# A change to a kernel

A Trainium2 kernel in Tile. Each change is traced through the code before it is run; then its result is given, and at the end why.

## The inputs

From the reference program:

~~~python
D_MODEL = 1024
BATCH = 1
SEQ = 256
DEPTH = 1
MEM_LEN = 256
POOL_WIDTH = D_MODEL // 2
POOL_WINDOWS = (2, 4, 8, 16)
POOL_GROUP = POOL_WIDTH // len(POOL_WINDOWS)
ATTN_WIDTH = D_MODEL - POOL_WIDTH
ATTN_HEAD_DIM = 64
ATTN_HEADS = ATTN_WIDTH // ATTN_HEAD_DIM
IN_WIDTH = POOL_WIDTH + 3 * ATTN_WIDTH
MOBA_BLOCK = 256
MOBA_TOPK = 3
Q_CHUNK = 16
XATTN_HEADS = 4
XATTN_HEAD_DIM = D_MODEL // XATTN_HEADS
D_FF = -(-8 * D_MODEL // (3 * 256)) * 256
DEEPNORM_ALPHA = (2.0 * DEPTH) ** 0.25
DEEPNORM_BETA = (8.0 * DEPTH) ** -0.25
LN_EPS = 1e-5
kernel_name = "hymba_pool_moba_deepnorm_layer"
_drawn_inputs = setup_inputs
def setup_inputs(seed: int = 0) -> dict:
    key = jax.random.key(seed)
    ks = jax.random.split(key, 20)
    f32 = jnp.float32
    nrm = lambda k, shape, s: jax.random.normal(k, shape, f32) * s
    L, D = DEPTH, D_MODEL
    return {
        "x": nrm(ks[0], (BATCH, SEQ, D), 1.0),
        "mem": nrm(ks[1], (BATCH, MEM_LEN, D), 1.0),
        "w_in": nrm(ks[2], (L, D, IN_WIDTH), D ** -0.5),
        "w_pool": nrm(ks[3], (L, len(POOL_WINDOWS), POOL_GROUP, POOL_GROUP), POOL_GROUP ** -0.5),
        "pool_scale": 1.0 + nrm(ks[4], (L, POOL_WIDTH), 0.02),
        "w_out": nrm(ks[5], (L, D, D), D ** -0.5 * DEEPNORM_BETA),
        "ln1_g": 1.0 + nrm(ks[6], (L, D), 0.02),
        "ln1_b": nrm(ks[7], (L, D), 0.02),
        "w_xq": nrm(ks[8], (L, D, D), D ** -0.5),
        "w_xkv": nrm(ks[9], (L, D, 2 * D), D ** -0.5),
        "w_xo": nrm(ks[10], (L, D, D), D ** -0.5 * DEEPNORM_BETA),
        "ln2_g": 1.0 + nrm(ks[11], (L, D), 0.02),
        "ln2_b": nrm(ks[12], (L, D), 0.02),
        "w_gate": nrm(ks[13], (L, D, D_FF), D ** -0.5),
        "w_up": nrm(ks[14], (L, D, D_FF), D ** -0.5),
        "w_down": nrm(ks[15], (L, D_FF, D), D_FF ** -0.5 * DEEPNORM_BETA),
        "ln3_g": 1.0 + nrm(ks[16], (L, D), 0.02),
        "ln3_b": nrm(ks[17], (L, D), 0.02),
    }
def setup_inputs(seed=0):
    import zlib
    import numpy as np
    out = dict(_drawn_inputs(seed))
    spreads = {}
    factors = {'pool_scale': 8.0,
     'ln1_b': 2.761,
     'ln2_g': 2.728,
     'ln2_b': 2.769,
     'ln3_g': 2.861,
     'ln3_b': 2.874}
    for name, (base, spread) in spreads.items():
        noise = np.random.default_rng([zlib.crc32(name.encode()), seed]).standard_normal(out[name].shape)
        drawn = base * np.exp(spread * noise) if base else spread * noise
        out[name] = __import__('jax').numpy.asarray(drawn.astype(out[name].dtype))
    for name, factor in factors.items():
        out[name] = (out[name] * factor).astype(out[name].dtype)
    return out
~~~

## The kernel

This version passes the check below. Parts that the changes do not touch are left out, as marked.

~~~python
# ... lines 1 to 4 stand in the diff
from concourse.masks import make_identity
from concourse._compat import with_exitstack
F32 = mybir.dt.float32
F32R = mybir.dt.float32r
AF = mybir.ActivationFunctionType
OP = mybir.AluOpType
AX = mybir.AxisListType
P = 128
D = 1024
S = 256
T = S // P
KD = D // P
CW = 256
# ... lines 18 to 21 left out
NFC = DFF // CW
WINDOWS = (2, 4, 8, 16)
PADW = 16
ALPHA = 2.0 ** 0.25
EPS = 1e-5
NEG = -3.0e38
RAW_BUFS, W_BUFS, LATE_BUFS = 7, 8, 1
A8_BUFS = 11
# ... lines 30 to 35 stand in the diff
LAST = DOWN[-2:]
ALL = slice(None)
CUT = 640
def r32(t):
    return t.bitcast(F32)
class Stream:
    def __init__(self, nc, raw_pool, pool):
        self.nc, self.raw_pool, self.pool = nc, raw_pool, pool
        self.fourth, self.held_raw = {}, {}
        self.src, self.raws, self.tiles, self.homes = [], [], [], []
        self.loads, self.splits = {}, {}
        self.used, self.held = 0, True
        self.pace, self.asked = 1, 0
        self.cuts, self.casts = {}, {}
        self.late, self.ahead = None, W_BUFS
    def add(self, src, parts=2):
        n = src.shape[1] // parts
        first = len(self.src)
        self.src += [src[:, i * n:(i + 1) * n, :] for i in range(parts)]
        return range(first, len(self.src))
    def add_fourth(self, src, of):
        number = len(self.src)
        self.src.append(src)
        self.fourth[number] = of
        self.held_raw[of] = number
        return number
    def before(self, number, load):
        self.loads.setdefault(number, []).append(load)
# ... lines 64 to 74 left out
                raw = self.raw_pool.tile(self.shape(i), F32, tag="raw", name=f"w{i}r")
# ... lines 76 to 86 left out
        self.late, self.ahead = (len(self.tiles), pool), W_BUFS + LATE_BUFS + 1
    def fetch_ahead(self):
        while len(self.raws) < len(self.src):
            i, done = len(self.raws), len(self.tiles)
            waiting = [j for j in range(len(self.homes), i)
# ... lines 92 to 95 left out
    def prepare(self, upto, eng=None):
        nc = self.nc
        while len(self.tiles) < min(upto, len(self.src)):
            i = len(self.tiles)
            src = self.src[i]
            for split in self.splits.pop(i, []):
                split()
            self.fetch(i + 1, nc.sync)
            raw = self.raws[i]
            shape = self.shape(i)
            pool = self.pool
            tags = [{"tag": "hi"}, {"tag": "lo"}]
            if self.late and (i - self.late[0]) % self.ahead < LATE_BUFS:
                pool = self.late[1]
            elif self.late and (i - self.late[0]) % self.ahead == LATE_BUFS:
                pool, tags = self.spare, [{"tag": "pair", "bufs": 3}] * 2
            hi = pool.tile(shape, F32R, name=f"w{i}h", **tags[0])
            lo = pool.tile(shape, F32R, name=f"w{i}l", **tags[1])
            for group in self.casts.get(i, [[slice(None)]]):
                for s in group:
                    nc.scalar.copy(hi[:, :, s], raw[:, :, s])
                if i + 1 in self.fourth:
                    self.fetch(i + 2, nc.sync)
                    nxt = self.raws[i + 1]
                    nc.vector.tensor_add(nxt[:, 0], self.raws[self.fourth[i + 1]][:, 0], nxt[:, 1])
                s = slice(group[0].start, group[-1].stop)
                (eng or nc.vector).tensor_sub(lo[:, :, s], raw[:, :, s], r32(hi[:, :, s]))
            self.tiles.append((hi, lo))
            self.fetch_ahead()
# ... lines 125 to 127 left out
    def get(self, numbers, k):
        n = self.src[numbers[0]].shape[1]
        self.prepare(numbers[k // n] + 1)
        self.asked += 1
        if not self.held and self.asked % self.pace == 0:
            self.prepare(min(self.used + self.ahead, len(self.tiles) + 1))
        return self.parts_of(numbers, k)
    def parts_of(self, numbers, k):
        n = self.src[numbers[0]].shape[1]
        hi, lo = self.tiles[numbers[k // n]]
        return hi[:, k % n, :], lo[:, k % n, :]
    def rows(self, numbers):
        return sum(self.src[i].shape[1] for i in numbers)
    def done(self, numbers, k):
        n = self.src[numbers[0]].shape[1]
        if k % n == n - 1:
            self.used += 1
# ... lines 145 to 151 stand in the diff
    dram = ctx.enter_context(tc.tile_pool(name="dram", bufs=1, space=bass.MemoryType.DRAM))
    rp = ctx.enter_context(tc.tile_pool(name="raw", bufs=RAW_BUFS, side="right"))
    wp = ctx.enter_context(tc.tile_pool(name="weights", bufs=W_BUFS))
    ap = ctx.enter_context(tc.tile_pool(name="acts", bufs=A8_BUFS))
    sp = ctx.enter_context(tc.tile_pool(name="small", bufs=3))
    pa = ctx.enter_context(tc.tile_pool(name="pacc", bufs=4, space=bass.MemoryType.PSUM))
    pb = ctx.enter_context(tc.tile_pool(name="pmisc", bufs=4, space=bass.MemoryType.PSUM))
    ctx.enter_context(tc.manual_schedule())
    early = ctx.enter_context(ExitStack())
    ep = early.enter_context(tc.tile_pool(name="early", bufs=1))
    def a8(name, dt=F32):
        return ap.tile([P, KD, S], dt, tag="a8", name=name)
    def bank(name):
        return pb.tile([P, 512], F32, tag="b", name=name)
    def accbank(name):
        return pa.tile([P, 512], F32, tag="acc", name=name)
    ws = Stream(nc, rp, wp)
    ws.spare = sp
    def cols(w, c):
        return ws.add(w[c])
    def rows(w, k0, c0, nk=1, width=D):
        return ws.add(w[k0 * P:(k0 + nk) * P, c0:c0 + width].rearrange("(k p) n -> p k n", p=P), 1)
# ... lines 174 to 183 left out
    c_v = [ws.add(block(w_qkv, (KD + i) * P * 1024, (2, 512)), 1) for i in range(KD // 2)]
    ws.cuts[0] = [(slice(0, 256), nc.scalar), (slice(256, 512), nc.scalar)]
    ws.casts[0] = [[slice(0, 128), slice(128, 256)], [slice(256, 512)]]
    c_u = [cols(w_u, c) for c in range(2)]
    c_xk = [cols(w_xk, c) for c in range(4)]
    mix_z = dram.tile([P, 2, len(MIXED), 512], F32, name="mix_z")
    mix_w = dram.tile([P, len(MIXED), 512], F32, name="mix_w")
    c_mix = [{}, {}]
    for j in range(len(MIXED)):
        c_mix[j]["y"] = ws.add(w_mix[:, 0:2, j, :], 1)[0]
        c_mix[j]["z"] = ws.add(mix_z[:, :, j, :], 1)[0]
    c_mix[0]["o"] = ws.add(w_mix[:, 3, :, :], 1)[0]
    for j in range(len(MIXED)):
        c_mix[j]["w"] = ws.add_fourth(mix_w[:, j:j + 1, :], c_mix[j]["y"])
# ... lines 198 to 204 stand in the diff
    c_dn = {}
    for j, c in enumerate(SUMMED):
        add = {"y": lambda: ws.add(w_sum[:, 0:2, j, :], 1)[0],
               "o": lambda: ws.add(w_sum[:, 3, j:min(j + 2, len(SUMMED)), :], 1)[0],
               "w": lambda: ws.add_fourth(sum_w[:, j:j + 1, :], c_dn[c]["y"]),
               "z": lambda: ws.add(sum_z[:, :, j, :], 1)[0]}
        c_dn[c] = {}
        for what in "ozyw" if c == SUMMED[-1] else "yowz" if j % 2 == 0 else "ywz":
            c_dn[c][what] = add[what]()
    for c in LAST:
        c_dn[c] = [ws.add(w_down[k * P:(k + 1) * P, :].rearrange("(k p) n -> p k n", p=P), 1)[0]
                   for k in (2 * c, 2 * c + 1)]
    xt = ap.tile([P, T, D], F32, tag="a8", name="xt")
    class Both:
        def __init__(self, name):
            self.tiles = [ap.tile([P, KD // 2, 2, S], F32R, tag="a8", name=f"{name}{i}") for i in range(2)]
        def parts(self, k, n, ts=ALL):
            t, j = self.tiles[k // 4], k % 4
            return t[:, j:j + n, 0, ts], t[:, j:j + n, 1, ts]
        def pair(self, k, ts=ALL):
            t, j = self.tiles[k // 4], k % 4
            return t[:, j, 0, ts], t[:, j, 1, ts]
        def both(self, k):
# ... lines 228 to 234 stand in the diff
    ws.homes += [home[1][:, 0:1, :], home[1][:, 1:2, :], home[1][:, 2:4, :]]
    def load_xt(k, n=2):
        nc.sync.dma_start(xr[:, k:k + n, :], block(x_t, k * P * S, (n, S)))
# ... lines 238 to 246 stand in the diff
    psc = pool_w[:, 4 * P:]
    def load_pool():
        nc.sync.dma_start(pool_w, w_pool)
    gb, gbs = {}, {}
    def load_norm(tag, i, v):
        def load():
            if i not in gbs:
                gbs[i] = ap.tile([P, 2, D], F32, tag="a8", name=f"gb{i}")
# ... lines 255 to 261 stand in the diff
        nc.sync.dma_start(mix_z, w_mix[:, 1:3])
        nc.sync.dma_start(mix_w, w_mix[:, 1])
    def load_first():
        gbs[1] = ap.tile([P, 2, D], F32, tag="a8", name="gb1")
# ... lines 266 to 274 stand in the diff
    def begin_sums(i):
        js = slice(i * THIRD, (i + 1) * THIRD)
        nc.sync.dma_start(sum_z[:, :, js], w_sum[:, 1:3, js])
    def begin_second(i):
        js = slice(i * THIRD, (i + 1) * THIRD)
        nc.sync.dma_start(sum_w[:, js], w_sum[:, 1, js])
    for i, c in enumerate((1, 2, 8)):
        ws.before(c_gu[c][0], lambda i=i: begin_sums(i))
        ws.before(c_gu[c][2], lambda i=i: begin_second(i))
    def add_to(dst, src):
        nc.gpsimd.dma_start(dst, src, accum_op=OP.add, max_dma_last_dim=8192)
    def add_quarters(i):
        js = slice(i * THIRD, (i + 1) * THIRD)
        add_to(sum_z[:, :, js], w_sum[:, 2:4, js])
        add_to(sum_w[:, js], sum_z[:, 1, js])
    ident = cp.tile([P, P], F32, name="ident")
# ... lines 291 to 307 left out
    def three(ps, w, y, start, stop, part=False):
        (wa, wb), (ya, yb) = w, y
        nc.tensor.matmul(ps, wa, ya, start=start, stop=False, skip_group_check=part)
        nc.tensor.matmul(ps, wa, yb, start=False, stop=False, skip_group_check=part)
        nc.tensor.matmul(ps, wb, ya, start=False, stop=stop, skip_group_check=part)
    def pair(hl, *ix):
        return hl[0][ix], hl[1][ix]
    def proj_both(pss, numbers, yT, group=KD):
        for k0 in range(0, KD, group):
            for k in range(k0, k0 + group):
                hi, _ = ws.get(numbers, k)
# ... lines 319 to 322 left out
            for k in range(k0, k0 + group):
                _, lo = ws.parts_of(numbers, k)
# ... lines 325 to 331 left out
    def proj_n(pss, numbers, yT, last=True):
# ... lines 333 to 338 left out
    def proj_rows(acc, chunks, get, pieces, first, last, free, again=False):
        last_k = sum(ws.rows(numbers) for numbers in chunks) - 1
        k0 = 0
        for numbers in chunks:
            nk = ws.rows(numbers)
            for t in sorted({piece[0] for piece in pieces}):
                for j in range(nk):
                    k = k0 + j
                    y = pair(get(k), ALL, slice(t * P, (t + 1) * P))
                    hi, lo = ws.get(numbers, j)
                    for piece in pieces:
                        if piece[0] == t:
                            s = slice(*piece[1:])
                            three(acc[piece], y, (hi[:, s], lo[:, s]), first and k == 0, last and k == last_k,
                                  again)
                    if free and t == pieces[-1][0]:
                        ws.done(numbers, j)
                    yield
            k0 += nk
    def run(gen, n=None):
        while n is None or n > 0:
            if next(gen, gen) is gen:
                return False
            n = None if n is None else n - 1
        return True
    def split(h, l, ps):
        nc.scalar.copy(h, ps)
        nc.vector.tensor_sub(l, ps, r32(h))
    def split_scaled(h, l, ps, scale):
        nc.scalar.mul(h, ps, scale)
        nc.vector.scalar_tensor_tensor(l, ps, scale, r32(h), op0=OP.mult, op1=OP.subtract)
    def transpose_tok(dst, tok, t, k0):
        ps = bank("tp")
        for k in range(4):
# ... lines 373 to 378 stand in the diff
        ps = bank("busy")
        spark = nc.const_aps.tensor(0.0, [P, P], F32)
        for _ in range(n):
            nc.tensor.matmul(ps[:, :P], spark, spark, start=True, stop=True)
    qk = [(accbank if i < 4 else bank)(f"pqk{i}") for i in range(8)]
    def keep_qk(i):
        dst, ps = qkT[:, i, :], qk[i]
        if i < 4:
            nc.scalar.mul(dst, ps[:, S:], HD ** -0.5)
            nc.vector.scalar_tensor_tensor(dst, ps[:, :S], HD ** -0.5, dst, op0=OP.mult, op1=OP.add)
        else:
            nc.scalar.copy(dst, ps[:, S:])
            nc.vector.tensor_add(dst, ps[:, :S], dst)
    def product_qk(k):
        x_hi, x_lo = xT.pair(k)
        first, last = k == 0, k == KD - 1
# ... lines 395 to 431 left out
        ws.before_split(c_qk[k][0], lambda k=k: split_xt(k))
# ... lines 433 to 449 left out
    ws.held = False
    for k in range(KD):
        ws.held = k >= 6
        product_qk(k)
    ws.held = False
    def exps(dst, src, mx, sign=1.0):
        sm = sp.tile([P, 2], F32, name="sm", bufs=6)
        for j in range(2):
            nc.scalar.activation(dst[:, j, :], src[:, j, :], AF.Exp, bias=mx[:, j:j + 1], scale=sign,
                                 accum_out=sm[:, j:j + 1])
        return sm
    def scaled(dst, sm):
        nc.vector.reciprocal(sm, sm)
        for j in range(2):
            nc.vector.tensor_scalar(dst[:, j, :], dst[:, j, :], sm[:, j:j + 1], None, op0=OP.mult)
    def negmax(src):
        mx = sp.tile([P, 2], F32, name="mx", bufs=6)
        nc.vector.tensor_reduce(mx, src, op=OP.max, axis=AX.X, negate=True)
        return mx
    probs = {}
    def scores(hq, t):
# ... lines 471 to 479 left out
        for j in range(2):
            pr = sp.tile([P, 2, S], F32, name="pr", bufs=PR_BUFS)[:, :, :w]
# ... lines 482 to 487 left out
        for pr, sm in todo:
            scaled(pr, sm)
    cT = ap.tile([P, 2, 4, S], F32R, tag="a8", name="cT")
    forms = ap.tile([P, len(MIXED), 8, P], F32, tag="a8", name="forms")
    pts, mixed = {}, {}
# ... lines 493 to 497 left out
    def add_forms(q, eng=nc.vector):
        eng.tensor_sub(q[..., 4:6, :], q[..., 0:2, :], q[..., 1:4:2, :])
        eng.tensor_sub(q[..., 6, :], q[..., 5, :], q[..., 0, :])
        eng.tensor_add(q[..., 7, :], q[..., 2, :], q[..., 6, :])
    def mix_forms(i):
        t = ap.tile([P, 2, 8, P], F32R, tag="a8", name=f"mix{i}")
        mixed[i] = t[:, 0], t[:, 1]
# ... lines 505 to 519 left out
    def attend(hp):
        s0, s1 = pts[hp]
        po = bank("po")
# ... lines 523 to 527 left out
        hi, lo = home_of(4 + hp)
# ... lines 529 to 545 left out
    def mix_pool(g):
        pm = bank("pm")
        nc.tensor.matmul(pm[:, :S], pool_w[:, g * P:(g + 1) * P], upad[:, g, PADW:], start=True, stop=True)
        hi, lo = home_of(g)
# ... lines 550 to 553 left out
    def do_v():
        pieces = [(t, 0, 512) for t in range(T)]
        acc = {piece: accbank("pv") for piece in pieces}
        yield from proj_rows(acc, c_v, xT.pair, pieces, True, True, True)
        for piece in pieces:
# ... lines 559 to 572 left out
        for f, ps in enumerate(pss):
            nc.scalar.copy(hi[:, f], ps[:, :S])
        for f, ps in enumerate(pss):
            nc.vector.tensor_sub(left[:, f], ps[:, :S], r32(hi[:, f]))
        for f, ps in enumerate(pss):
            nc.vector.tensor_add(lo[:, f], ps[:, S:], left[:, f])
    def do_xk():
        for c in range(4):
            pss = [accbank("pxk") for _ in range(2)]
            yield from proj_both(pss, c_xk[c], mT, KD if c else 4)
            left = sp.tile([P, 2, S], F32, name="xkl", tag="pr", bufs=PR_BUFS)
            split_both(*[y[:, 2 * c:2 * c + 2, :] for y in xkT], left, pss)
    v, u, xk = do_v(), do_u(), do_xk()
    ws.pace = 3
# ... lines 587 to 607 left out
    ws.held = True
# ... lines 609 to 611 left out
    ws.held = False
# ... lines 613 to 619 left out
    ws.pace = 2
# ... lines 621 to 626 left out
    for i in range(len(MIXED)):
        mix_forms(i)
    run(xk)
    ws.pace = 1
    early.close()
    late = ctx.enter_context(tc.tile_pool(name="late", bufs=LATE_BUFS))
    rows_of = {}
# ... lines 634 to 640 stand in the diff
            self.st = sp.tile([P, 4, 6], F32, name="st")
            self.n = 0
        def add(self, c0, c1, acc):
            self.sum(c0, c1, acc)
            self.measure(c0, c1)
        def sum(self, c0, c1, acc):
            s = slice(c0, c1)
            nc.vector.scalar_tensor_tensor(self.r[:, s], self.tok[:, s], ALPHA, acc, op0=OP.mult, op1=OP.add)
        def measure(self, c0, c1, src=None):
            nc.vector.bn_stats(self.st[:, self.n, :], self.r[:, c0:c1] if src is None else src)
            if self.n == 0:
                squares = self.st[:, 0, 2:3]
                nc.vector.tensor_scalar(squares, squares, EPS * D, None, op0=OP.add)
            self.n += 1
        def stats(self):
            self.mv = sp.tile([P, 2], F32, name="mv")
            nc.vector.bn_aggr(self.mv, self.st[:, :self.n, :])
            self.rs = sp.tile([P, 1], F32, name="rs")
            nc.gpsimd.tensor_tensor(self.rs, self.mv[:, 1:2], mhalf, op=OP.pow)
        def centre(self, c0, c1, src=None):
            s = slice(c0, c1)
            r = self.r[:, s]
            nc.vector.scalar_tensor_tensor(r, r if src is None else src, self.mv[:, 0:1], gb["g", self.i][:, s],
                                           op0=OP.subtract, op1=OP.mult)
        def scale(self, c0, c1):
            s = slice(c0, c1)
            nc.vector.scalar_tensor_tensor(self.dst[:, s], self.r[:, s], self.rs, gb["b", self.i][:, s],
                                           op0=OP.mult, op1=OP.add)
        def scale_rows(self, c0, c1):
            s = slice(c0, c1)
            nc.scalar.activation(self.dst[:, s], self.r[:, s], AF.Copy, bias=0.0, scale=self.rs)
# ... lines 672 to 677 stand in the diff
                self.centre(*half)
            for half in HALVES:
# ... lines 680 to 701 stand in the diff
                return got
    h1 = ap.tile([P, T, D], F32, tag="a8", name="h1")
# ... lines 704 to 719 stand in the diff
            ws.next()
    class Shared:
        def __init__(self, norms, m):
            self.norms, self.m = norms, m
            self.sums = [sp.tile([P, 512], F32, name=name, tag="pr", bufs=PR_BUFS) for name in ("m1", "u2", "u3")]
        def residual(self, t, half, y):
            norm, s = self.norms[t], slice(*half)
            nc.vector.scalar_tensor_tensor(norm.r[:, s], norm.tok[:, s], ALPHA, y, op0=OP.mult, op1=OP.add)
        def combine(self, *rows):
            m, (m1, u2, u3) = self.m, self.sums
            lower, upper = HALVES
            if 0 in rows:
                nc.scalar.copy(m1, m[1])
                self.residual(0, lower, m[1])
                nc.vector.tensor_add(u2, m[6], m1)
                self.residual(0, upper, m[5])
            if 1 in rows:
                nc.vector.tensor_add(u3, m[7], u2)
                self.residual(1, upper, m[5])
            for t in rows:
                r = self.norms[t].r[:, slice(*upper)]
                nc.vector.tensor_sub(r, r, (u2, u3)[t])
            if 1 in rows:
# ... lines 743 to 759 stand in the diff
        shared.combine(t)
        for half in HALVES:
            add(norm, *half, until(mix)[1])
            norm.measure(*half)
        if t == 0:
            norm.stats()
            for half in HALVES:
                norm.centre(*half)
# ... lines 768 to 773 stand in the diff
        ws.next()
    norm.finish()
    h1T = Both("h1T")
    xv = [ap.tile([P, T, D], F32R, tag="a8", name=f"xv{i}") for i in range(2)]
    def do_xv():
        acc = {piece: accbank("xv") for piece in PIECES}
        yield from proj_rows(acc, c_xv, mT.pair,
                             PIECES, True, True, True)
        for t, c0, c1 in PIECES:
            split(xv[0][:, t, c0:c1], xv[1][:, t, c0:c1], acc[t, c0, c1])
    gv = do_xv()
    run(gv, 8)
    for t in range(T):
        for k0 in (0, 4):
# ... lines 788 to 794 stand in the diff
        yield from proj_both(pss, c_xq[h], h1T)
        xqT[h] = hi, lo = [sp.tile([P, 2, S], F32R, name=f"xq{i}", tag="pr", bufs=PR_BUFS) for i in range(2)]
        left = sp.tile([P, 2, S], F32, name="xql", tag="pr", bufs=PR_BUFS)
        for f, ps in enumerate(pss):
            nc.scalar.mul(hi[:, f], ps[:, :S], 256 ** -0.5)
            nc.vector.scalar_tensor_tensor(left[:, f], ps[:, :S], 256 ** -0.5, r32(hi[:, f]),
# ... lines 801 to 808 stand in the diff
        for n, (t, kk, q, k) in enumerate(order):
# ... lines 810 to 832 stand in the diff
    xscores(0)
    run(xq[1])
    run(xq[2], 3)
    xprobs_t(0)
# ... lines 837 to 878 stand in the diff
        if c in SUMMED:
            t = (late if c == 8 else ap).tile([P, 2, 8, P], F32R, tag="a8", name=f"g{c}")
            gT[c] = t[:, 0], t[:, 1]
            return
        if not shared:
            shared.append(ap.tile([P, 2, 8, P], F32R, tag="a8", name="go"))
        j = LAST.index(c)
        gT[c] = tuple(shared[0][:, n, 4 * j:4 * j + 4] for n in range(2))
    def gated_pair(c, k, t):
        return pair(gT[c], ALL, 2 * k + t)
    sg0 = sp.tile([P, T, CW], F32, name="sg", tag="pr", bufs=PR_BUFS)
    def gated_row(t, ps):
        sg = sg0[:, t, :]
        nc.scalar.activation(sg, ps[:, :CW], AF.Silu, bias=0.0, scale=1.0)
# ... lines 893 to 900 left out
    class Gated:
        def __init__(self, c, pss):
            self.c, self.pss = c, pss
            self.forms = sp.tile([P, 8, P], F32, name="sq", tag="pair", bufs=3)
            gate = self.forms[:, 0:4].rearrange("p (f t) s -> p f (t s)", f=2)
            self.sums = [gate, sp.tile([P, 2, S], F32, name="sg", tag="pr", bufs=PR_BUFS)]
        def add(self):
            for i, y in enumerate(self.sums):
                for f in range(2):
                    ps = self.pss[2 * i + f]
                    nc.scalar.copy(y[:, f, :], ps[:, S:])
                    nc.vector.tensor_add(y[:, f, :], ps[:, :S], y[:, f, :])
        def multiply(self):
            gate, up = self.sums
            nc.scalar.activation(gate, gate, AF.Silu, bias=0.0, scale=1.0)
            nc.vector.tensor_mul(gate, gate, up)
        def split(self):
            gated_parts(self.c)
            hi, lo = gT[self.c]
            q, n = self.forms, 4
            if self.c in SUMMED:
                n = 8
                add_forms(q)
            split(hi[:, :n], lo[:, :n], q[:, :n])
# ... lines 925 to 938 stand in the diff
            ws.widen(late)
            for i in range(2):
                add_quarters(i)
        if c == 7:
            add_quarters(2)
        gu = proj_both(pss, c_gu[c], h2T, KD if c < NFC - 3 else 4)
        run(gu, 2)
        if left:
            left.multiply()
# ... lines 948 to 953 stand in the diff
        if c == NFC - 1:
            run(gu, 7)
            ws.held = True
        run(gu)
        left = Gated(c, pss)
        left.add()
    ws.held = False
    ws.next()
    def store(t, y, c0, c1, queue=nc.sync):
        queue.dma_start(out[t * P:(t + 1) * P, c0:c1], y[:, c0:c1])
    m = {n: accbank(f"m{n}") for n in (1, 2, 3, 5)}
    m |= {n: bank(f"m{n}") for n in (7, 6, 4, 0)}
# ... lines 966 to 969 left out
    def summed(c):
# ... lines 971 to 976 left out
        for what in order:
            number = c_dn[c][what]
# ... lines 979 to 985 left out
    QUARTERS = {2: (0, 0, 512), 3: (0, 512, D), 4: (1, 0, 512), 0: (1, 512, D)}
    def pieces():
        for group in (((2, 0, 512),), ((3, 0, 512),), ((4, 0, 512),), ((0, 0, 256),), ((0, 256, 512),)):
            n, c0, c1 = group[0]
# ... lines 990 to 992 left out
            for c in LAST:
                for k, number in enumerate(c_dn[c]):
                    ws.prepare(number + 1)
                    for n, c0, c1 in group:
                        t, first, _ = QUARTERS[n]
# ... lines 998 to 1014 left out
    norms = [Norm(3, t, h2[:, t, :]) for t in range(T)]
    Shared(norms, m).combine(0, 1)
    rest = [sp.tile([P, CW], F32R, name=f"rest{i}", tag="pr", bufs=PR_BUFS) for i in range(2)]
    nc.scalar.copy(rest[0], norms[1].r[:, 768:])
    dn = pieces()
    norm = norms[0]
    for half in HALVES:
# ... lines 1022 to 1025 left out
    for half in HALVES:
        norm.centre(*half)
    for half in HALVES:
# ... lines 1029 to 1031 left out
    norm = norms[1]
# ... lines 1033 to 1036 left out
    acc = until(dn)
    norm.measure(768, D, acc)
    norm.stats()
    norm.centre(768, D, acc)
    norm.centre(CUT, 768)
    norm.centre(0, CUT)
    diag = sp.tile([P, P], F32, name="diag", tag="pr", bufs=PR_BUFS)
    nc.scalar.activation(diag, ident, AF.Copy, bias=0.0, scale=norm.rs)
    ps = bank("end")[:, :D - CUT]
    nc.tensor.matmul(ps, ident, gb["b", 3][:, CUT:], start=True, stop=False)
    nc.tensor.matmul(ps, diag, norm.r[:, CUT:], start=False, stop=True)
    norm.scale(0, 512)
    store(1, norm.r, 0, 512)
    nc.scalar.copy(norm.r[:, CUT:], ps)
    store(1, norm.r, CUT, D, nc.scalar)
    norm.scale(512, CUT)
# ... lines 1053 to 1059 stand in the diff
    from concourse.bass_utils import run_bass_kernel_spmd
    nc = bacc.Bacc("TRN2", target_bir_lowering=False, num_devices=1, dynamic_dma_scratch_size=1024)
    arrays, args = {}, []
    given = {name: np.asarray(a).reshape(np.shape(a)[1:]) for name, a in inputs.items()}
    def transposed(a):
        return a.reshape(S, KD, P).transpose(2, 1, 0)
    def chunks(w):
        return w.reshape(KD, P, -1, CW).transpose(2, 1, 0, 3)
    given["w_pool"] = np.concatenate([given["w_pool"].transpose(1, 0, 2).reshape(P, 4 * P),
                                      given["pool_scale"].reshape(4, P).T], axis=1)
    def blocks(a, groups):
        a = a.reshape(-1, P, a.shape[1])
# ... lines 1072 to 1077 stand in the diff
    given["w_qkv"] = np.concatenate([first.ravel(), w_in[3 * P:, 512:1536].ravel(), blocks(w_in[:, 1536:], pairs)])
    given["w_u"], given["w_xk"] = chunks(given["w_in"][:, :512]), chunks(given["w_xkv"][:, :D])
    given["w_xq"] = chunks(given["w_xq"])
    given["w_gu"] = np.concatenate([chunks(given["w_gate"]), chunks(given["w_up"])], axis=3)
    def quarters(w, which):
# ... lines 1083 to 1088 stand in the diff
        args.append(nc.dram_tensor(f"in_{name}", a.shape, mybir.dt.from_np(a.dtype), kind="ExternalInput").ap())
    args.append(nc.dram_tensor("out_0", (S, D), F32, kind="ExternalOutput").ap())
    with tile.TileContext(nc) as tc:
        decoder_layer(tc, *args)
    r = run_bass_kernel_spmd(nc, [arrays], core_ids=[0])
    return r.results[0]["out_0"].reshape(1, S, D)
~~~

## The check

Each version is built for the chip and then run in the instruction-level simulator with its race detector on. The run must end, and the outputs must be finite and agree with the reference within bounds. A version can fail by a data race, a semaphore race, a deadlock, NaN or inf, wrong values, a read of memory that it has not written, or a refusal by the build. The simulator fills memory that was never written with NaN and refuses most reads of bytes that still belong to an earlier tile. Tile gives a tile its slot at its first write; tiles of one tag take their slots in the order in which the code first writes them, while other ready work may be reordered; a deadlock over slots is found when the kernel is built. The race detector takes semaphore waits and drains, with what follows from them, as order. Queue order serves between TensorE's matmuls and transposes, except in the row-tile case below; on another engine it does not order a compute instruction's write after an earlier compute instruction's read, whatever the distance. It also counts as data races, when nothing orders them, two engines on one PSUM bank and 32-partition quadrant, reads included; two matmuls from different row tiles of one tiling mode into one bank and quadrant; and two Pool instructions in which different Q7 cores both read or both write the same 16 partitions, the cores being counted from each operand's start partition. A wait on an engine's compute instruction covers its earlier compute instructions. Most reads of SBUF or PSUM bytes last written under another tensor's name are refused, padding included.

## Change 1, to the kernel above

~~~diff
--- before.py
+++ after.py
@@ -1,4 +1,5 @@
 from contextlib import ExitStack
+from itertools import chain
 import concourse.bass as bass
 import concourse.tile as tile
 from concourse import mybir
@@ -30,6 +31,7 @@
 PR_BUFS = 6
 BUSY = 7
 MIXED = (2, 0)
+CROSSED = (0, 1)
 SINGLE = (2, 3, 6, 7)
 DOWN = (1, 2, 3, 4, 5, 6, 7, 8, 10, 0, 9)
 SUMMED = DOWN[:-2]
@@ -145,7 +147,7 @@
 @with_exitstack
 def decoder_layer(
     ctx: ExitStack, tc: tile.TileContext, x, x_t, mem_t, w_qkv, w_u, w_pool, w_out,
-    w_mix, ln1, w_xq, w_xk, w_xkv, w_xo, ln2_g, ln2_b, w_gu, w_down, w_sum, ln3_g, ln3_b, out,
+    w_mix, ln1, w_xq, w_xk, w_xkv, w_xo, w_xs, ln2, ln2_t, w_gu, w_down, w_sum, ln3_g, ln3_b, out,
 ):
     nc = tc.nc
     cp = ctx.enter_context(tc.tile_pool(name="const", bufs=1))
@@ -198,7 +200,16 @@
     c_one = [rows(w_out, k, 0) for k in SINGLE]
     c_xv = [rows(w_xkv, k, D) for k in range(KD)]
     c_xq = [cols(w_xq, c) for c in range(4)]
-    c_xo = [rows(w_xo, k, 0) for k in range(KD)]
+    xo_z = dram.tile([P, 2, len(CROSSED), 512], F32, name="xo_z")
+    xo_w = dram.tile([P, len(CROSSED), 512], F32, name="xo_w")
+    c_xo = [{}, {}]
+    for j in range(len(CROSSED)):
+        c_xo[j]["y"] = ws.add(w_xs[:, 0:2, j, :], 1)[0]
+        c_xo[j]["z"] = ws.add(xo_z[:, :, j, :], 1)[0]
+    c_xo[0]["o"] = ws.add(w_xs[:, 3, :, :], 1)[0]
+    for j in range(len(CROSSED)):
+        c_xo[j]["w"] = ws.add_fourth(xo_w[:, j:j + 1, :], c_xo[j]["y"])
+    c_xone = [rows(w_xo, k, 0) for k in range(2 * len(CROSSED), KD)]
     c_gu = [ws.add(w_gu[c], 4) for c in range(NFC)]
     sum_z = dram.tile([P, 2, len(SUMMED), 512], F32, name="sum_z")
     sum_w = dram.tile([P, len(SUMMED), 512], F32, name="sum_w")
@@ -228,7 +239,8 @@
             return self.tiles[k // 4][:, k % 4].rearrange("p a s -> p (a s)")
     xT, mT = Both("xT"), Both("mT")
     def load_x():
-        nc.sync.dma_start(xt, x.rearrange("(t p) d -> p t d", p=P))
+        for t in range(T):
+            nc.sync.dma_start(xt[:, t, :], x[t * P:(t + 1) * P, :])
     xr = a8("xr")
     home = [ap.tile([P, 4, 512], F32, tag="a8", name=f"wr{i}") for i in range(2)]
     ws.homes = [home[0][:, n:n + 1, :] for n in range(4)]
@@ -238,9 +250,11 @@
     def split_xt(k, n=2):
         split(*xT.parts(k, n), xr[:, k:k + n, :])
     mr = []
-    def load_mem():
-        mr.append(a8("mr"))
-        nc.sync.dma_start(mr[0], mem_t)
+    def load_mem(i):
+        if not mr:
+            mr.append(a8("mr"))
+        ks = slice(4 * i, 4 * i + 4)
+        nc.sync.dma_start(mr[0][:, ks, :], mem_t[:, ks, :])
     def split_mem(k):
         split(*mT.parts(k, 4), mr[0][:, k:k + 4, :])
     pool_w = ep.tile([P, 4 * P + 4], F32, name="pool_w")
@@ -255,7 +269,8 @@
             gb[tag, i] = gbs[i][:, "gb".index(tag), :]
             nc.sync.dma_start(gb[tag, i], v[None, :].to_broadcast([P, D]))
         return load
-    ws.before(c_v[3][0], load_mem)
+    for i in range(2):
+        ws.before(c_v[3][0], lambda i=i: load_mem(i))
     ws.before(c_xk[1][0], load_pool)
     ws.before(c_mix[0]["y"], load_x)
     def begin_mix():
@@ -266,9 +281,19 @@
         nc.sync.dma_start(gbs[1], ln1[None, :, :].to_broadcast([P, 2, D]))
         gb["g", 1], gb["b", 1] = (gbs[1][:, i, :] for i in range(2))
     ws.before(c_xk[1][1], begin_mix)
+    def begin_cross():
+        for j in range(len(CROSSED)):
+            nc.sync.dma_start(xo_z[:, :, j, :], w_xs[:, 1:3, j, :])
+        nc.sync.dma_start(xo_w, w_xs[:, 1])
+    turned = cp.tile([P, 2, KD], F32, name="turned")
+    def load_second():
+        gbs[2] = ap.tile([P, 2, D], F32, tag="a8", name="gb2")
+        nc.sync.dma_start(gbs[2], ln2[None, :, :].to_broadcast([P, 2, D]))
+        gb["g", 2], gb["b", 2] = (gbs[2][:, i, :] for i in range(2))
     ws.before(c_one[0][0], load_first)
-    ws.before(c_xq[2][0], load_norm("g", 2, ln2_g))
-    ws.before(c_xo[0][0], load_norm("b", 2, ln2_b))
+    ws.before(c_one[1][0], begin_cross)
+    ws.before(c_xq[1][0], lambda: nc.sync.dma_start(turned, ln2_t))
+    ws.before(c_gu[1][0], load_second)
     ws.before(c_dn[5]["y"], load_norm("g", 3, ln3_g))
     ws.before(c_dn[5]["w"], load_norm("b", 3, ln3_b))
     THIRD = len(SUMMED) // 3
@@ -373,6 +398,15 @@
             nc.tensor.transpose(ps[:, k * P:(k + 1) * P], tok[:, (k0 + k) * P:(k0 + k + 1) * P], ident)
         ts = slice(t * P, (t + 1) * P)
         split(*dst.parts(k0, 4, ts), ps.rearrange("p (k t) -> p k t", k=4))
+    def transpose_unit(dst, tok, t, k0):
+        ps = bank("tp")
+        for k in range(4):
+            nc.tensor.transpose(ps[:, k * P:(k + 1) * P], tok[:, (k0 + k) * P:(k0 + k + 1) * P], ident)
+        y = sp.tile([P, 4, P], F32, name="turn", tag="pr", bufs=PR_BUFS)
+        for k in range(4):
+            nc.scalar.activation(y[:, k, :], ps[:, k * P:(k + 1) * P], AF.Identity,
+                                 bias=turned[:, 1, k0 + k:k0 + k + 1], scale=turned[:, 0, k0 + k:k0 + k + 1])
+        split(*dst.parts(k0, 4, slice(t * P, (t + 1) * P)), y)
     qkT = a8("qkT")
     qT, kT = qkT[:, 0:4, :], qkT[:, 4:8, :]
     def keep_busy(n):
@@ -634,7 +668,7 @@
     class Norm:
         def __init__(self, i, t, tok, dst=None):
             self.i, self.tok = i, tok
-            if t == 0:
+            if i not in rows_of:
                 rows_of[i] = ap.tile([P, T, D], F32, tag="a8", name=f"r{i}")
             self.r = rows_of[i][:, t, :]
             self.dst = self.r if dst is None else dst
@@ -672,6 +706,19 @@
         def add_bias(self, c0, c1):
             s = slice(c0, c1)
             nc.gpsimd.tensor_add(self.dst[:, s], self.dst[:, s], gb["b", self.i][:, s])
+        def unit(self):
+            shift = sp.tile([P, 1], F32, name="shift")
+            nc.vector.scalar_tensor_tensor(shift, self.mv[:, 0:1], -1.0, self.rs, op0=OP.mult, op1=OP.mult)
+            for c0, c1 in HALVES:
+                s = slice(c0, c1)
+                nc.scalar.activation(self.r[:, s], self.r[:, s], AF.Identity, bias=shift, scale=self.rs)
+        def vectors(self):
+            for c0, c1 in HALVES:
+                s = slice(c0, c1)
+                nc.vector.tensor_mul(self.r[:, s], self.r[:, s], gb["g", self.i][:, s])
+                yield
+                nc.vector.tensor_add(self.r[:, s], self.r[:, s], gb["b", self.i][:, s])
+                yield
         def finish(self):
             self.stats()
             for half in HALVES:
@@ -680,22 +727,6 @@
                 self.scale(*half)
     HALVES = ((0, 512), (512, D))
     PIECES = tuple((t, *half) for t in range(T) for half in HALVES)
-    def project(chunks, get, held, homes, pieces=PIECES):
-        acc = {piece: home("acc") for piece, home in zip(PIECES, homes)}
-        if pieces != PIECES:
-            (*_, (_, _, c), _), last = pieces, PIECES[-1]
-            acc[pieces[-2]], acc[pieces[-1]] = acc[last][:, :c - last[1]], bank("acc")[:, :last[2] - c]
-        head, rest = chunks[:-held], chunks[-held:]
-        done = sum(ws.rows(numbers) for numbers in head)
-        if head:
-            yield from proj_rows(acc, head, get, PIECES, True, pieces != PIECES, True)
-        ws.prepare(ws.used + ws.ahead)
-        ws.prepare(ws.used + ws.ahead, nc.gpsimd)
-        ws.held = True
-        for piece in pieces:
-            yield from proj_rows(acc, rest, lambda k: get(done + k), [piece], not head or piece[1] % 512 != 0, True,
-                                 piece == pieces[-1], bool(head) and pieces != PIECES)
-            yield piece, acc[last] if pieces != PIECES and piece == pieces[-2] else acc[piece]
     def until(gen):
         for got in gen:
             if got is not None:
@@ -704,16 +735,14 @@
     PLAN = {"y": ((0, 2, 2), (1, 3, 7)), "z": ((1, 5, 5), (0, 7, 4)), "w": ((0, 4, 3), (1, 6, 6))}
     mm = {n: accbank(f"m{n}") for n in (2, 3, 1, 6)}
     mm |= {n: bank(f"m{n}") for n in (5, 7, 4, 0)}
-    def mix_pairs():
-        def product(what, c, half, of, n, form):
-            number = c_mix[c][what]
-            ws.prepare(number + 1)
-            hi, lo = ws.tiles[number]
-            three(mm[n], pair(mixed[of], ALL, form), (hi[:, half], lo[:, half]), of == 0, True, True)
+    def seven(m, numbers, forms):
         for what, j in (("y", 0), ("z", 0), ("y", 1), ("z", 1), ("o", 0), ("w", 0), ("w", 1)):
             for half, of, n, form in ([(0, 0, 1, 0), (1, 1, 1, 0)] if what == "o" else
                                       [(half, j, n, form) for half, n, form in PLAN[what]]):
-                product(what, j, half, of, n, form)
+                number = numbers[j][what]
+                ws.prepare(number + 1)
+                hi, lo = ws.tiles[number]
+                three(m[n], pair(forms[of], ALL, form), (hi[:, half], lo[:, half]), of == 0, True, True)
                 ws.next()
                 yield
             ws.used += 1
@@ -743,17 +772,15 @@
                 self.residual(1, lower, u3)
     def add(norm, c0, c1, acc):
         nc.vector.tensor_add(norm.r[:, c0:c1], acc, norm.r[:, c0:c1])
-    def mix_ones():
+    def ones(m, numbers, get):
         ws.prepare(ws.used + ws.ahead)
-        ws.prepare(ws.used + ws.ahead, nc.gpsimd)
         ws.held = True
         for piece, n in zip(PIECES, (2, 3, 4, 0)):
-            yield from proj_rows({piece: mm[n]}, c_one, lambda k: (cT[:, 0, k], cT[:, 1, k]), [piece], n == 0, True,
-                                 piece == PIECES[-1], True)
-            yield piece, mm[n]
-    run(mix_pairs())
+            yield from proj_rows({piece: m[n]}, numbers, get, [piece], n == 0, True, piece == PIECES[-1], True)
+            yield piece, m[n]
+    run(seven(mm, c_mix, mixed))
     norms = [Norm(1, t, xt[:, t, :], h1[:, t, :]) for t in range(T)]
-    mix = mix_ones()
+    mix = ones(mm, c_one, lambda k: (cT[:, 0, k], cT[:, 1, k]))
     run(mix, 1)
     shared = Shared(norms, mm)
     for t, norm in enumerate(norms):
@@ -768,6 +795,8 @@
             for half in HALVES:
                 norm.scale_rows(*half)
             norm.add_bias(0, D)
+            add_to(xo_z, w_xs[:, 2:4])
+            add_to(xo_w, xo_z[:, 1])
     run(mix)
     ws.held = False
     for _ in range(2):
@@ -788,7 +817,7 @@
             transpose_tok(h1T, h1[:, t, :], t, k0)
             run(gv, 2)
     run(gv)
-    oT = (a8("oTh", F32R), a8("oTl", F32R))
+    crossed, others = {}, ap.tile([P, 2, 4, S], F32R, tag="a8", name="others")
     xqT, xpr, xpt = {}, {}, {}
     def do_xq(h):
         pss = [(bank if h == 0 else accbank)("pxq") for _ in range(2)]
@@ -801,8 +830,8 @@
                                            op0=OP.mult, op1=OP.subtract)
             nc.vector.scalar_tensor_tensor(lo[:, f], ps[:, S:], 256 ** -0.5, left[:, f],
                                            op0=OP.mult, op1=OP.add)
-    def xscores(h):
-        ps = bank("xs").rearrange("p (t s) -> p t s", t=2)
+    def xscores(h, home=None):
+        ps = (home or bank("xs")).rearrange("p (t s) -> p t s", t=2)
         q_hi, q_lo = xqT[h]
         order = [(t, kk, q_hi, k) for t in range(T) for kk in range(2) for k in xkT]
         order += [(t, kk, q_lo, xkT[0]) for t in range(T) for kk in range(2)]
@@ -810,23 +839,35 @@
             nc.tensor.matmul(ps[:, t, :], q[:, kk, t * P:(t + 1) * P], k[:, 2 * h + kk], start=n == 0,
                              stop=q is q_lo and kk == 1, skip_group_check=True)
         pr = sp.tile([P, 2, S], F32, name="xpr", tag="pr", bufs=PR_BUFS)
-        scaled(pr, exps(pr, ps, negmax(ps)))
+        sm = exps(pr, ps, negmax(ps))
+        nc.vector.reciprocal(sm, sm)
+        for t in range(T):
+            nc.scalar.activation(pr[:, t, :], pr[:, t, :], AF.Copy, bias=0.0, scale=sm[:, t:t + 1])
         xpr[h] = pr
-    def xprobs_t(h):
-        pp = bank("xpt").rearrange("p (s t) -> p s t", s=2)
+    def xprobs_t(h, home=None):
+        pp = (home or bank("xpt")).rearrange("p (s t) -> p s t", s=2)
         for s in range(2):
             for t in range(T):
                 nc.tensor.transpose(pp[:, s, t * P:(t + 1) * P], xpr[h][:, t, s * P:(s + 1) * P], ident)
         st = sp.tile([P, 2, 2, S], F32R, name="xst", tag="pair", bufs=3)
         xpt[h] = st[:, 0], st[:, 1]
         split(*xpt[h], pp)
-    def xattend(h):
-        po = bank("xo").rearrange("p (d t) -> p d t", d=2)
+    def xattend(h, home=None):
+        po = (home or bank("xo")).rearrange("p (d t) -> p d t", d=2)
         for dd in range(2):
             for s in range(2):
                 c = h * 256 + dd * P
                 three(po[:, dd, :], pair(xv, ALL, s, slice(c, c + P)), pair(xpt[h], ALL, s), s == 0, s == 1)
-        split(oT[0][:, 2 * h:2 * h + 2, :], oT[1][:, 2 * h:2 * h + 2, :], po)
+        if h in CROSSED:
+            q = sp.tile([P, 8, P], F32, name="xforms", tag="pair", bufs=3)
+            nc.scalar.copy(q[:, 0:4].rearrange("p (d t) s -> p d (t s)", d=2), po)
+            add_forms(q)
+            t = ap.tile([P, 2, 8, P], F32R, tag="a8", name=f"cross{h}")
+            crossed[h] = t[:, 0], t[:, 1]
+            split(*crossed[h], q)
+            return
+        j = 2 * (h - len(CROSSED))
+        split(others[:, 0, j:j + 2, :], others[:, 1, j:j + 2, :], po)
     xq = [do_xq(h) for h in range(XH)]
     run(xq[0])
     run(xq[1], 7)
@@ -837,42 +878,54 @@
     run(xq[2], 4)
     xscores(1)
     run(xq[2])
+    xattend(0)
     run(xq[3], 3)
     xprobs_t(1)
     run(xq[3], 4)
     xscores(2)
-    xattend(0)
+    run(xq[3], 5)
+    xattend(1)
     run(xq[3])
+    homes = [bank(f"x{i}") for i in range(4)]
+    xm = {n: accbank(f"x{n}") for n in (2, 3, 5, 7)} | {1: homes[3], 4: homes[2], 6: homes[0], 0: homes[1]}
+    xo = seven(xm, c_xo, crossed)
+    xprobs_t(2, homes[0])
+    run(xo, 2)
+    xscores(3, homes[1])
+    run(xo, 2)
+    xattend(2, homes[2])
+    run(xo, 4)
+    xprobs_t(3, homes[0])
+    run(xo, 2)
+    xattend(3, homes[1])
+    run(xo)
     h2T = Both("h2T")
-    h2 = ap.tile([P, T, D], F32, tag="a8", name="h2")
-    xo = project(c_xo, lambda k: (oT[0][:, k], oT[1][:, k]), 4, (accbank,) * 4)
-    xattend(1)
+    h2 = ap.tile([P, T, D], F32, tag="a8", name="r2")
+    rows_of[2] = h2
+    norms = [Norm(2, t, h1[:, t, :]) for t in range(T)]
+    xo = ones(xm, c_xone, lambda k: (others[:, 0, k], others[:, 1, k]))
     run(xo, 1)
-    xprobs_t(2)
-    run(xo, 2)
-    xscores(3)
-    xattend(2)
-    run(xo, 3)
-    xprobs_t(3)
-    run(xo, 2)
-    xattend(3)
-    norm = Norm(2, 0, h1[:, 0, :], h2[:, 0, :])
+    Shared(norms, xm).combine(0, 1)
+    norm = norms[0]
     for half in HALVES:
-        norm.add(*half, until(xo)[1])
-    norm.finish()
-    norm = Norm(2, 1, h1[:, 1, :], h2[:, 1, :])
+        add(norm, *half, until(xo)[1])
+        norm.measure(*half)
+    norm.stats()
+    norm.unit()
+    norm = norms[1]
     acc0 = until(xo)[1]
     warm = sp.tile([P, 40], F32, name="warm", bufs=1)[:, 0:1]
     nc.scalar.activation(warm, mhalf, AF.Silu, bias=0.0, scale=1.0)
-    run(xo, 3)
-    norm.add(*HALVES[0], acc0)
-    transpose_tok(h2T, h2[:, 0, :], 0, 0)
-    norm.add(*HALVES[1], until(xo)[1])
+    run(xo, 1)
+    add(norm, *HALVES[0], acc0)
+    norm.measure(*HALVES[0])
+    transpose_unit(h2T, h2[:, 0, :], 0, 0)
+    run(xo, 2)
+    transpose_unit(h2T, h2[:, 0, :], 0, 4)
+    add(norm, *HALVES[1], until(xo)[1])
+    norm.measure(*HALVES[1])
     norm.stats()
-    transpose_tok(h2T, h2[:, 0, :], 0, 4)
-    for half in HALVES:
-        norm.centre(*half)
-        norm.scale(*half)
+    norm.unit()
     run(xo)
     gT, shared = {}, []
     def gated_parts(c):
@@ -925,14 +978,14 @@
     first = [bank("pg") for t in range(T)]
     gu0 = proj_n({0: first[0]}, c_gu[0], h2T, False)
     run(gu0, 7)
-    transpose_tok(h2T, h2[:, 1, :], 1, 0)
+    transpose_unit(h2T, h2[:, 1, :], 1, 0)
     run(gu0)
     gated_row(0, first[0])
-    transpose_tok(h2T, h2[:, 1, :], 1, 4)
+    transpose_unit(h2T, h2[:, 1, :], 1, 4)
     ws.held = False
     run(proj_n({1: first[1]}, c_gu[0], h2T))
     gated_row(1, first[1])
-    left = None
+    left, later = None, chain(*(norm.vectors() for norm in norms))
     for c in range(1, NFC):
         pss = [(accbank if c % 2 else bank)("pg") for _ in range(4)]
         if c == 3:
@@ -948,6 +1001,7 @@
         run(gu, 2)
         if left:
             left.split()
+            run(later, 1)
         else:
             run(gu, 4)
             gated_t()
@@ -1053,7 +1107,7 @@
     store(1, norm.r, 512, CUT)
     run(dn)
 _INS = ["x", "x_t", "mem_t", "w_qkv", "w_u", "w_pool", "w_out", "w_mix", "ln1", "w_xq", "w_xk",
-        "w_xkv", "w_xo", "ln2_g", "ln2_b", "w_gu", "w_down", "w_sum", "ln3_g", "ln3_b"]
+        "w_xkv", "w_xo", "w_xs", "ln2", "ln2_t", "w_gu", "w_down", "w_sum", "ln3_g", "ln3_b"]
 def kernel(**inputs):
     import numpy as np
     import concourse.bacc as bacc
@@ -1072,6 +1126,8 @@
         return np.concatenate([a[g].transpose(1, 0, 2).ravel() for g in groups])
     w_in, pairs = given["w_in"], [[k, k + 1] for k in range(0, KD, 2)]
     given["ln1"] = np.stack([given["ln1_g"], given["ln1_b"]])
+    given["ln2"] = np.stack([given["ln2_g"], given["ln2_b"]])
+    given["ln2_t"] = given["ln2"].reshape(2, KD, P).transpose(2, 0, 1)
     given["x_t"] = blocks(given["x"].T, [[0], [1]] + pairs[1:])
     given["mem_t"] = transposed(given["mem"])
     first = w_in[:3 * P, 512:1536].reshape(3, P, 2, 512).transpose(0, 2, 1, 3)
@@ -1083,6 +1139,7 @@
         w = w.reshape(-1, 2, P, 2, 512)[list(which)]
         return np.stack([w[:, i, :, j].transpose(1, 0, 2) for i, j in ((1, 0), (1, 1), (0, 1), (0, 0))], axis=1)
     given["w_sum"], given["w_mix"] = quarters(given["w_down"], SUMMED), quarters(given["w_out"], MIXED)
+    given["w_xs"] = quarters(given["w_xo"], CROSSED)
     for name in _INS:
         a = np.ascontiguousarray(given[name])
         arrays[f"in_{name}"] = a
~~~

### Trace

1. The diff in order.
   - `CROSSED`, `chain`, and new inputs `w_xs`, `ln2`, `ln2_t`.
   - `c_xo` becomes seven stream entries plus `c_xone` (k = 4..7), with DRAM tiles `xo_z` and `xo_w`.
   - `load_x` and `load_mem` are cut in two.
   - `begin_cross`, `turned` (const pool) and `load_second` (one `a8` tile, `gb2`) are added, and `load_second` hangs on `c_gu[1][0]`.
   - `transpose_unit` takes one bank `b` and one `pr` tile.
   - `Norm` gains `unit` and `vectors`. `project` goes; `seven` and `ones` come.
   - `xattend` fills `cross0`, `cross1` and `others` (all `a8`).
   - Four `b` banks become `homes`, three of them lent to the attention before the sums use them.
   - `run(later, 1)` joins the `c` loop.

2. Stream order against `seven`. `c_xo` adds y0, z0, y1, z1, o, w0, w1, and `seven` consumes y0, z0, y1, z1, o, w0, w1. Each entry adds one to `ws.used`, so seven entries give seven. `o` is `w_xs[:, 3, :, :]`, shape [128, 2, 512]; half 0 goes with crossed[0] and half 1 with crossed[1], both into n = 1. This closes.

3. Are the DRAM sums written before the stream loads them? `begin_cross` fires at the fetch of `c_one[1][0]`. `add_to(xo_z, w_xs[:, 2:4])` and `add_to(xo_w, xo_z[:, 1])` stand in the t == 0 part of norm 1. `c_xo[0]["z"]` lies behind 8 `c_xv` and 8 `c_xq` entries, which exceeds the 7 raw buffers beyond the prepared tiles at that point. Tile adds the semaphores, and the shapes [P, 2, 2, 512] agree. Closed by `c_xv` and `c_xq` standing between.

4. Bank loans. `xprobs_t(2, homes[0])` runs, then two steps (y0 into x2, x3). `xscores(3, homes[1])` runs, then two steps (z0 into x5, x7). `xattend(2, homes[2])` runs, then four steps (y1, z1). `xprobs_t(3, homes[0])` runs, then two steps (o into homes[3]). `xattend(3, homes[1])` runs, then w0 and w1 go into x4 = homes[2] and x6 = homes[0]. x0 = homes[1] is first used by `ones` with `n == 0` as its start flag. Each loan ends before its sum's start matmul in program order, and Tile orders the readers. Does any sum run in a lent bank? None does. The PSUM skill page says `first_mm` clears a whole bank per quadrant; each sum has its own bank, so no group is cleared by another.

5. Does `transpose_unit` find a `b` bank? `Shared(norms, xm).combine(0, 1)` reads m[1] = homes[3] and m[6] = homes[0] for the last time, so two banks come free before the first `tp`. That closes.

6. Values. `ln2_t` is reshape(2, 8, 128).transpose(2, 0, 1) = (128, 2, 8), matching `turned`. `unit` leaves (r − mean)·rs, and the transposed form scales by g and adds b per partition. `vectors` later does the same along the free axis on `h2`, after the transposes in program order. The [P, 1] scale and bias are legal on ScalarE.

7. Step count of `later`. D_FF = 2816, so NFC = 11 and c runs 1..10. `left` is None at c = 1, so `run(later, 1)` runs at c = 2..10, nine times. Two norms give 2 × 4 = 8 steps: c = 2 multiplies norm 0's first half, c = 5 adds its second, c = 6 starts norm 1, c = 8 multiplies norm 1's second half and c = 9 adds b to it. All eight run before `Norm(3, ...)`. Values close, but `gb2` is now read until c = 9.

8. Can the 11 `a8` slots (`A8_BUFS = 11`, unchanged) carry that? First, when `gb2` is taken: `c_gu[1][0]` is 15 entries after y0, so its raw fetch falls around the start of `seven`. Live then, at most: `h1`, `xv` 2, `xkT` 2 if it lies there, `cross0`, `cross1`, `gb2`, which is 8, and `others` makes 9. No trouble at this point.

9. The same count through the `c` loop. Every tile is 8192 bytes with tag `a8`, so each takes one slot.
   - `h2T`: 2, read by `proj_both(pss, c_gu[c], h2T, ...)` up to c = 10.
   - `h2`: 1, kept for `Norm(3, t, h2[:, t, :])`.
   - `go`: 1, written for chunk 0 at c = 1 and still wanted for chunk 9 and `pieces`.
   - `g1`, `g2`, and so on: one per trip. `left` at trip c is Gated(c − 1), so `g1` is written at c = 2, `g2` at c = 3, `g6` at c = 7. All stay for the down projection.
   - `gb2`: 1, until c = 9.
   
   After trip c = 7: 2 + 1 + 1 + 6 + 1 = 11. All slots are taken.

10. Trip c = 8: `left.split()` for chunk 7 calls `gated_parts(7)`. 7 is in `SUMMED`, and `(late if c == 8 else ap)` gives `ap`, so `g7` is a twelfth tile. Its first write, `nc.scalar.copy` within `split(hi[:, :n], lo[:, :n], q[:, :n])`, needs a slot. Which of the eleven can go? `h2T` is still needed by the matmuls of c = 8, 9 and 10, `h2` by norm 3, and `go` and `g1`..`g6` by the down projection. Only `gb2` could, and its last readers are the `vectors` steps of c = 8 and c = 9, issued after `left.split()`.

11. Was this room there before? The old kernel read the norm 2 vectors in `norm.finish()` and in `norm.centre` / `norm.scale` before the loop, so `gb2` was free: 2 + 1 + 1 + 7 = 11, an exact fit, with chunk 8 in `late`. The new lifetime adds one.

12. Could the later `vectors` steps go first? They are VectorE work, and the VectorE half of the split, `nc.vector.tensor_sub(l, ps, r32(h))`, reads `g7`'s hi part and precedes them in the code. The kernel enters `tc.manual_schedule()`, so the written order is taken as kept per engine: VectorE waits for ScalarE's copy, that copy waits for `gb2`'s slot, and `gb2` waits for VectorE's later steps. That is a cycle. If the scheduler lifted the ready `vectors` steps over the split, the slot would come free. This is the remaining doubt.

13. Remaining places. `xforms` shares tag `pair` at 4096 bytes, the size of `sq`. `turned` adds 64 bytes. `ws.prepare(..., nc.gpsimd)` was removed after an identical prepare, so it did no work. None fails.

14. Weighing. Numbers and banks close. The slot count exceeds 11 at `g7`, with the only releasable tile held by instructions behind the one that needs it. The build would find it before any simulation, so the forecast is a deadlock over `a8` slots.

Verdict before the run: it deadlocks (chance of passing: 13 in 100).

### Result

The version deadlocked.

~~~text
DeadlockException: Deadlock detected!
Tile w114r_3050 (needed by I-3051, InstDMACopy from kernel.py::79) is waiting for a slot of tag 'raw' of pool 'raw' (bufs=7); all of that tag's slots are held by w107r_2856, w108r_2870, w109r_2884, w110r_2955, w111r_2969, w112r_2983, w113r_2997.
Tile g7_3031 (needed by I-3035, InstTensorCopy from kernel.py::390) is waiting for a slot of tag 'a8' of pool 'acts' (bufs=11); all of that tag's slots are held by g1_2345, g2_2472, g3_2584, g4_2696, g5_2807, g6_2920, gb2_1854, go_2254, h2T0_1969, h2T1_1970, r2_1971.
Tile pg_3233 (needed by I-3237, InstMatmult from kernel.py::345) is waiting for a slot of tag 'b' of pool 'pmisc' (bufs=4); all of that tag's slots are held by pg_3009, pg_3010, pg_3011, pg_3012.
If the tiles on a line above must be live at the same time, raise bufs= for their tag or give some of them another tag.
  line 1148, in kernel: with tile.TileContext(nc) as tc:
~~~

## Trying a fix

Steps 9 to 12 found it: `g7_3031` waits while `gb2_1854` holds the eleventh `a8` slot for `vectors` steps at c = 8 and 9. The repair tried here ends those reads before `g7`; two steps per trip do so by c = 5, adding no tile.

~~~diff
--- before.py
+++ after.py
@@ -1002,5 +1002,5 @@
         if left:
             left.split()
-            run(later, 1)
+            run(later, 2)
         else:
             run(gu, 4)
~~~

The eight steps now fall in trips c = 2 to 5, so `gb2` is released before `g6` and `g7` are written. Then `h2T` 2, `r2`, `go` and `g1` to `g7` make exactly 11, as in the kernel before the change. The steps still follow the last transposes of `h2`, and no tile is added. The risk is a later fault that the deadlock hid, since nothing of this version has been simulated: a race around the lent banks or the DRAM sums. Chance of passing: 84 in 100.

The patched version passed the check.

The pass confirms that ending the `gb2` reads at c = 5 lets the build order the program; the patched version was not run on a chip. The patch cures the fault, since the slot is really free before `g7` is written. It gives up the even spread of one vector step per trip. One step in every trip from c = 1, placed before any `left.split()`, would also end by c = 8; no run tested that.

## Why change 1 failed

The rule that decides the case is stated with the check: a tile takes its slot at its first write, and a deadlock over slots is found at the build. The waits of the `raw` and `b` lines are likely consequences, since ScalarE and VectorE stand still.

Before the change the norm 2 vectors were read for the last time ahead of the loop, which protected the exact fit of `A8_BUFS = 11`.

On a chip. The build stops while the instructions are being ordered, so no program exists and nothing reaches a chip.

The trace in hindsight. Steps 9, 10 and 12 decided it and hold. The recount gives the eleven holders that the message names (`h2` prints as `r2`), with `g7` as the tile waiting.

The result settles step 12's doubt: the later `vectors` steps were not lifted over the split. The pass of the patched version agrees with step 7's count of eight steps, by which two steps per trip end at c = 5. Step 8's live count leaned on left-out lines for `xkT`, and step 3 rests partly on the left-out parts of `fetch_ahead`; the patched version passed with both places as they stand.

To carry over. When a change moves the last read of a pooled tile into a later loop, recount the live tiles of that tag at each trip, and check that the step that frees a slot does not itself wait, through its engine's order or its data, for the write that needs the slot.
